# A change to a kernel

A Trainium2 kernel in raw Bass. Each change is traced through the code before it is run; then its result is given, and at the end why.

## The inputs

From the reference program:

~~~python
D_MODEL = 1024
BATCH = 1
SEQ = 1024
DEPTH = 2
DEC_BATCH = 8
DEC_SEQ = 4
PAST_LEN = 512
PAGE_SIZE = 128
HEAD_DIM = 128
N_MIXERS = 2
DIL_GROUPS = ((128, 1), (512, 4), (2048, 16))
N_GROUPS = len(DIL_GROUPS)
HEADS_PER_GROUP = 4
N_HEADS_A = N_GROUPS * HEADS_PER_GROUP
WIDTH_A_QKV = N_HEADS_A * HEAD_DIM
WIDTH_A_OUT = HEADS_PER_GROUP * HEAD_DIM
N_MEM = 256
MEM_HEADS = 4
WIDTH_MEM = MEM_HEADS * HEAD_DIM
N_HEADS_B = 8
WIDTH_B = N_HEADS_B * HEAD_DIM
CONV_W = 4
CHUNK = 64
BRANCH_A = WIDTH_A_OUT + WIDTH_MEM
BRANCH_B = WIDTH_B + WIDTH_MEM
IN_A = 3 * WIDTH_A_QKV + WIDTH_MEM + BRANCH_A
IN_B = 3 * WIDTH_B + 2 * N_HEADS_B + WIDTH_MEM + BRANCH_B
N_LAYERS_A = (DEPTH + 1) // 2
N_LAYERS_B = DEPTH // 2
N_BUCKETS = 32
MAX_EXACT = N_BUCKETS // 2
MAX_DIST = 2048
EPS = 1e-6
NEG = -1e30
SCALE = HEAD_DIM ** -0.5
kernel_name = 'dilated_swa_gated_delta_hybrid_step'
_drawn_inputs = setup_inputs
def setup_inputs(seed: int = 0) -> dict:
    key = jax.random.key(seed)
    ks = iter(jax.random.split(key, 32))
    def nrm(shape, scale):
        return jax.random.normal(next(ks), shape, jnp.float32) * scale
    def win(g):
        return (N_LAYERS_A, DEC_BATCH, min(DIL_GROUPS[g][0], PAST_LEN), HEADS_PER_GROUP, HEAD_DIM)
    mem_shape = (DEPTH, DEC_BATCH, N_MEM, MEM_HEADS, HEAD_DIM)
    dt = jnp.exp(jax.random.uniform(next(ks), (N_LAYERS_B, N_HEADS_B), jnp.float32,
                                    math.log(1e-3), math.log(1e-1)))
    return {
        'x_prompt': nrm((BATCH, SEQ, D_MODEL), 1.0),
        'x_sample': nrm((DEC_BATCH, DEC_SEQ, D_MODEL), 1.0),
        'cache_win_k0': nrm(win(0), 1.0),
        'cache_win_v0': nrm(win(0), 1.0),
        'cache_win_k1': nrm(win(1), 1.0),
        'cache_win_v1': nrm(win(1), 1.0),
        'cache_win_k2': nrm(win(2), 1.0),
        'cache_win_v2': nrm(win(2), 1.0),
        'state_conv': nrm((N_LAYERS_B, DEC_BATCH, CONV_W - 1, 3 * WIDTH_B), 1.0),
        'state_delta': nrm((N_LAYERS_B, DEC_BATCH, N_HEADS_B, HEAD_DIM, HEAD_DIM), 0.1),
        'cache_mem_k': nrm(mem_shape, 1.0),
        'cache_mem_v': nrm(mem_shape, 1.0),
        'mem_prompt': nrm((BATCH, N_MEM, D_MODEL), 1.0),
        'norm_w': 1.0 + nrm((DEPTH, D_MODEL), 0.02),
        'final_norm_w': 1.0 + nrm((D_MODEL,), 0.02),
        'rel_bias': nrm((N_BUCKETS, N_HEADS_A), 0.5),
        'w_in_a': nrm((N_LAYERS_A, D_MODEL, IN_A), D_MODEL ** -0.5),
        'w_out_a': nrm((N_LAYERS_A, BRANCH_A, D_MODEL), BRANCH_A ** -0.5),
        'w_in_b': nrm((N_LAYERS_B, D_MODEL, IN_B), D_MODEL ** -0.5),
        'conv_w': nrm((N_LAYERS_B, CONV_W, 3 * WIDTH_B), CONV_W ** -0.5),
        'a_log': jnp.log(jax.random.uniform(next(ks), (N_LAYERS_B, N_HEADS_B), jnp.float32, 1.0, 16.0)),
        'dt_bias': jnp.log(jnp.expm1(dt)),
        'o_norm_w': 1.0 + nrm((N_LAYERS_B, HEAD_DIM), 0.02),
        'w_out_b': nrm((N_LAYERS_B, BRANCH_B, D_MODEL), BRANCH_B ** -0.5),
        'w_mem_kv': nrm((DEPTH, D_MODEL, 2 * WIDTH_MEM), D_MODEL ** -0.5),
    }
def setup_inputs(seed=0):
    import zlib
    import numpy as np
    out = dict(_drawn_inputs(seed))
    spreads = {}
    factors = {}
    for name, (base, spread) in spreads.items():
        noise = np.random.default_rng([zlib.crc32(name.encode()), seed]).standard_normal(out[name].shape)
        drawn = base * np.exp(spread * noise) if base else spread * noise
        out[name] = jnp.asarray(drawn.astype(out[name].dtype))
    for name, factor in factors.items():
        out[name] = (out[name] * factor).astype(out[name].dtype)
    return out
~~~

## The kernel

This version passes the check below. Parts that the changes do not touch are left out, as marked.

~~~python
import math
from contextlib import ExitStack
import numpy as np
import concourse.bass as bass
from concourse import mybir
from concourse.alu_op_type import AluOpType as ALU
F32 = mybir.dt.float32
ACT = mybir.ActivationFunctionType
AX = mybir.AxisListType.X
P = 128
D = 1024
KD = D // P
SEQ = 1024
NT = SEQ // P
NB, DT = 8, 4
NS = NB * DT
TOK = SEQ + NS
E = 128
H = 4
# ... lines 20 to 22 left out
HB = 8
WB = HB * E
NMEM = 256
CW = 4
NBUCKET = 32
EPS = 1e-6
NEG = -1e30
SCALE = E ** -0.5
OW = E + 2
PART = TOK // 3
TAIL = SEQ - 2 * PART
RING = 4
# ... lines 35 to 45 left out
def shape_constants():
# ... lines 47 to 65 left out
    mats = [np.eye(P), j <= i, np.ones((P, P)),
# ... lines 67 to 76 left out
    mats = np.stack([np.asarray(m, np.float32) for m in mats], 1)
# ... lines 78 to 81 left out
(M_SCUM, M_SONE, M_SGE, M_SGT, M_SBLK, M_HSEL) = range(M_LEV + LEVELS, M_LEV + LEVELS + 6)
NMATS = M_HSEL + 1
def after(eng, sem, value):
    if not isinstance(value, int) or value > 0:
        eng.wait_ge(sem, value)
class Chain:
    def __init__(self, nc, eng, name):
        self.eng, self.sem, self.n = eng, nc.alloc_semaphore(name), 0
    def __call__(self, ins):
        self.n += 1
        ins.then_inc(self.sem, 1)
        self.eng.wait_ge(self.sem, self.n)
class Ring:
    def __init__(self, nc, tile, block_of):
        self.slots, self.block_of, self.begun = tile, block_of, 0
        self.loaded = [nc.alloc_semaphore(f"weights_loaded{i}") for i in range(RING)]
        self.used = nc.alloc_semaphore("weights_used")
    def load(self, sp, end):
        for b in range(self.begun, end):
            after(sp, self.used, b - RING + 1)
            sp.dma_start(self.slots[:, b % RING, :, :],
                         self.block_of(b).rearrange("(k p) c -> p k c", p=P)).then_inc(self.loaded[b % RING], 16)
        self.begun = max(self.begun, end)
    def wait(self, pe, b):
        pe.wait_ge(self.loaded[b % RING], 16 * (b // RING + 1))
def build(nc, ins, outs):
    (x_prompt, x_sample, ck0, cv0, ck1, cv1, ck2, cv2, state_conv, state_delta, cmk, cmv, mem_prompt,
     norm_w, final_w, rel_bias, w_in_a, w_out_a, w_in_b, conv_w, a_log, dt_bias, o_norm_w, w_out_b,
     w_mem, c_toep, c_samp, c_mats) = ins
# ... lines 111 to 120 left out
    at = [0]
    def take(*shape, rows=P):
        n = int(np.prod(shape))
        v = sb[0:rows, at[0]:at[0] + n]
        at[0] += n
        assert at[0] <= size, at
        if len(shape) == 2:
            v = v.rearrange("p (a b) -> p a b", b=shape[1])
        elif len(shape) == 3:
            v = v.rearrange("p (a b c) -> p a b c", b=shape[1], c=shape[2])
        return v
    mats = take(NMATS, P)
    mat = lambda m: mats[:, m, :]
    ident = mat(M_ID)
    hT_at = at[0]
    hT = take(KD, TOK)
    brT = take(12, TOK)
    NMB = 8
# ... lines 139 to 165 left out
    ring = Ring(nc, take(RING, KD, P), weight_block)
    mkT = take(2 * H, NMEM)
    mv = take(4, H * E)
# ... lines 169 to 172 left out
    bias_s = take(6, P)
    stat = take(64)
    epsc = take(1)
    rbase = at[0]
    bank = [nc.alloc_psum_tensor(f"bank{i}", [P, 512], F32) for i in range(8)]
    copies = nc.alloc_semaphore("copies")
    stored = {n: nc.alloc_semaphore(f"stored_{n}") for n in (
        "mem", "kv", "new_rows", "x1", "state", "conv", "sample_states0", "sample_states1", "y0", "y1")}
    w_out_in = [nc.alloc_semaphore(f"w_out_in{l}") for l in range(2)]
    phase_sems = []
    def sem(name):
        phase_sems.append(nc.alloc_semaphore(name))
        return phase_sems[-1]
    def phase_over():
        nc.clear_and_free_semaphores(list(phase_sems))
        phase_sems.clear()
        nc.all_engine_barrier()
    at[0] = rbase
# ... lines 191 to 194 left out
    b2 = take(H, P)
    ocomb = take(NT, P)
    wcomb = take(4, 3 * NT)
    og = [brT[:, 8 + g, 0:NT * OW].rearrange("p (a b) -> p a b", b=OW) for g in range(3)]
    ow = brT[:, 11, 0:NT * OW].rearrange("p (a b) -> p a b", b=OW)
    tabs_in = brT[0:33, 4:8, :].rearrange("p a b -> p (a b)")
    c_tp, c_sp = tabs_in[:, 0:9 * P], tabs_in[:, 9 * P:33 * P]
    relx = brT[0:33, 8, 0:12]
    memT = take(KD, 2, P)
    vT_m = take(2, NMEM)
# ... lines 205 to 324 stand in the diff
        pool.wait_ge(b2_set, 1)
        pool.wait_ge(tab_copied, 16)
        pool.dma_start(b01[:, :, :], bass.AP(toep.tensor, P - 1, [[3 * P - 1, P], [P * 3 * P, 2 * H], [1, 256]])
                       ).then_inc(tab_in, 16)
        for r in range(2):
# ... lines 330 to 344 stand in the diff
        @block.tensor
        def _(pe):
            def turn(b):
                pe.wait_ge(mem_ev, b + 1)
# ... lines 349 to 403 stand in the diff
    def permuted(v, g, u):
        if g != 1:
            return v[:, u * P:(u + 1) * P]
        o = 512 * (u // 4) + u % 4
        return v[:, o:o + 4 * P - 3:4]
    wide = lambda g, u: g == 3 or (g == 0 and u > 0) or (g == 1 and u >= 4)
    kprev = lambda g, u: u - 1 if g == 0 else u - 4
    m1_ev, m1_tr, m1_tev = (sem(f"mem1_{n}") for n in ("read", "turned", "turned_read"))
    (pj_done, pj_read, sc_done, sc_read, mx_done, p_done, p_norm, t_done, t_read, pv_done, o_read,
     og_out, og_in, comb_w, comb_e, comb_o) = (sem(n) for n in (
# ... lines 414 to 419 left out
    PARTS = [(j, k) for j in range(1, 9) for k in range(KD)]
# ... lines 421 to 425 left out
    def ended_beside(g, u):
        return [j for j, k in parts_beside(g, u) if k == KD - 1]
    with nc.Block() as block:
        @block.sync
        def _(sp):
            ring.load(sp, B0 + 6)
            for s in range(NSTAGE):
                h, g = s // 4, s % 4
                e0 = EBASE[g] + 56 * h
                if g < 3:
                    sp.wait_ge(t_read, e0 + (6, 6, 8)[g])
                    for src, dst in ((ktok, (pk0, pk1, pk2)[g]), (vtok, (pv0, pv1, pv2)[g])):
                        d = dst[0, 0, :, h, :]
                        if g == 0:
                            sp.dma_start(d, src[:, NT - 1, :]).then_inc(kv_out, 16)
                        elif g == 1:
                            sp.dma_start(d.rearrange("(i r) e -> i r e", r=4), src[:, 4:8, :]).then_inc(kv_out, 16)
                        else:
                            for r in range(2):
                                sp.dma_start(d.rearrange("(i a r) e -> r i a e", a=8, r=2)[r],
                                             src[64 * r:64 * r + 64, :, :]).then_inc(kv_out, 16)
# ... lines 447 to 472 left out
        def _(pe):
            def piece(s, j, ks=range(KD)):
                i, part_ = j // 3, j % 3
                b = 3 * s + i
                if ks[0] == 0:
                    if part_ == 0:
                        ring.wait(pe, B0 + b)
# ... lines 480 to 483 left out
                if ks[-1] == KD - 1:
                    m.then_inc(pj_done if part_ < 2 else ring.used, 1)
# ... lines 486 to 489 left out
            def mem_block(b):
                ring.wait(pe, BM + b)
                after(pe, m1_ev, b - 1)
                for k in range(KD):
                    m = nc.tensor.matmul(bank[b % 2][:, 0:NMEM], ring.slots[:, (BM + b) % RING, k, :], memT[:, k, :, :],
                                         start=k == 0, stop=k == KD - 1)
                m.then_inc(ring.used, 1)
            def mem_turn(b):
                pe.wait_ge(m1_ev, b + 1)
                after(pe, m1_tev, b)
                src = mkT[:, H + b, :] if b < 4 else vT_m[:, b % 2]
# ... lines 501 to 582 left out
        def _(act):
            def piece(s, j):
# ... lines 585 to 593 left out
                else:
                    act.wait_ge(ring.used, B0 + b + 1)
                n = PART if part_ < 2 else TAIL
                src, dst = bank[part_][:, 0:n], qkv[:, s % 2, i, part_ * PART:part_ * PART + n]
                if g == 2:
                    src = src.rearrange("e (i r) -> e i r", r=16)
                    dst = qkv[:, s % 2, i, 0:SEQ].rearrange("e (r i) -> e i r", r=16)[:, part_ * PART // 16:
                                                                                         (part_ * PART + n) // 16]
                m = nc.scalar.activation(dst, src, f)
                if part_ == 2:
                    if g < 3:
                        dst = (qs, ks, vs)[i][:, g, h * NS:(h + 1) * NS]
                    else:
                        dst = (qms[:, h * NS:(h + 1) * NS], zs[:, h, :], zs[:, H + h, :])[i]
                    m = nc.scalar.activation(dst, bank[2][:, TAIL:PART], f)
                m.then_inc(pj_read, 1)
            def exps(s, u):
# ... lines 611 to 616 left out
                else:
                    o = ow if g else og[0]
                    nm, l = o[:, u, E:E + 1], o[:, u, E + 1:E + 2]
                nc.scalar.activation(pr[:, x % 2, c:256], sS[:, x % 2, c:256], ACT.Exp, bias=nm,
                                     accum_out=l).then_inc(p_done, 1)
            for j in range(9):
                piece(0, j)
            for s in range(NSTAGE):
# ... lines 625 to 627 left out
                for u in range(8):
# ... lines 629 to 634 left out
                    if more:
                        for j in ended_beside(s % 4, u):
                            piece(s + 1, j)
                    else:
                        act.wait_ge(ring.used, BM + u + 1)
                        if u >= 4:
                            after(act, m1_tr, u - 1)
                        nc.scalar.copy(mkT[:, H + u, :] if u < 4 else vT_m[:, u % 2], bank[u % 2][:, 0:NMEM]
                                       ).then_inc(m1_ev, 1)
# ... lines 644 to 652 stand in the diff
            def top(s, u):
                g, x, h = s % 4, unit(s, u), s // 4
                c = 0 if wide(g, u) else P
                dve.wait_ge(sc_done, x + 1)
                after(dve, p_done, x - 1)
                if g == 3:
                    i = nc.vector.tensor_scalar(sS[:, x % 2, :], sB[x % 2][:, 0:256], SCALE, None, ALU.mult)
                else:
                    bias = b2[:, h, :] if g == 2 else b01[:, g * H + h, c:256]
                    i = nc.vector.scalar_tensor_tensor(out=sS[:, x % 2, c:256], in0=sB[x % 2][:, c:256], scalar=SCALE,
                                                       in1=bias, op0=ALU.mult, op1=ALU.add)
                i.then_inc(sc_read, 1)
                dve.wait_ge(sc_read, x + 1)
                nm = stat[:, u:u + 1] if g == 3 else (ow if g else og[0])[:, u, E:E + 1]
                nc.vector.reduce_max(nm, sS[:, x % 2, c:256], axis=AX, negate=True).then_inc(mx_done, 1)
            def normed(s, u):
                g, x, h = s % 4, unit(s, u), s // 4
                if g == 3:
                    dve.wait_ge(p_done, x + 1)
                    own(nc.vector.reciprocal(stat[:, 16 + u:17 + u], stat[:, 8 + u:9 + u]))
                    nc.vector.tensor_scalar(pr[:, x % 2, :], pr[:, x % 2, :], stat[:, 16 + u:17 + u], None,
# ... lines 674 to 688 left out
            def weights(h):
# ... lines 690 to 702 left out
                own(nc.vector.tensor_tensor(r, wcomb[:, 2, 0:NT], wcomb[:, 2, NT:2 * NT], ALU.add))
                own(nc.vector.tensor_tensor(r, r, wcomb[:, 2, 2 * NT:3 * NT], ALU.add))
                own(nc.vector.reciprocal(m, r))
# ... lines 706 to 708 left out
            def mem_turned(b):
                dve.wait_ge(m1_tr, b + 1)
                dst = (mk_tok if b < 4 else mv)[:, 2:4, (b % 4) * E:(b % 4 + 1) * E]
                nc.vector.tensor_copy(dst, bank[2][:, 0:NMEM].rearrange("p (c e) -> p c e", e=E)).then_inc(m1_tev, 1)
            for s in range(NSTAGE):
                h, g = s // 4, s % 4
                e = EBASE[g] + 56 * h
                if g < 3:
                    after(dve, kv_out, 16 * (8 * h + (0, 2, 4)[g]))
                    for t in range(4):
                        turned(e + t, vtok[:, 2 * t:2 * t + 2, :])
                    for t, u in enumerate(((6, 4) if g == 0 else (4, 6) if g == 1 else (0, 2, 4, 6))):
                        turned(e + 4 + t, ktok[:, u:u + 2, :])
                if g == 2:
# ... lines 723 to 728 stand in the diff
                        probs_turned(s, u - 1)
                    normed(s, u)
                    if u:
                        outputs(s, u - 1)
                    if u and s == NSTAGE - 1:
                        mem_turned(u - 1)
                    if g == 3 and u == 4:
                        weights(h)
                probs_turned(s, 7)
                if s == NSTAGE - 1:
                    mem_turned(7)
                outputs(s, 7)
                if g == 3:
                    for t in range(4):
                        e = EBASE[3] + 56 * h + 8 + t
                        dve.wait_ge(t_done, e + 1)
                        nc.vector.tensor_tensor(brT[:, h, t * 256:(t + 1) * 256], tB[e % 2][:, 0:256],
                                                qkv[:, s % 2, 1, t * 256:(t + 1) * 256], ALU.mult).then_inc(t_read, 1)
# ... lines 747 to 752 stand in the diff
                pool.wait_ge(comb_w, 2 * h + 2)
                after(pool, t_read, EBASE[4] * h)
                w = lambda g: wcomb[:, 2, g * NT:(g + 1) * NT].unsqueeze(2).to_broadcast([P, NT, E])
                own(nc.gpsimd.tensor_tensor(ocomb[:, :, :], og[0][:, :, 0:E], w(0), ALU.mult))
                own(nc.gpsimd.tensor_tensor(og[1][:, :, 0:E], og[1][:, :, 0:E], w(1), ALU.mult))
                own(nc.gpsimd.tensor_tensor(og[2][:, :, 0:E], og[2][:, :, 0:E], w(2), ALU.mult))
                own(nc.gpsimd.tensor_tensor(ocomb[:, :, :], ocomb[:, :, :], og[1][:, :, 0:E], ALU.add))
                nc.gpsimd.tensor_tensor(ocomb[:, :, :], ocomb[:, :, :], og[2][:, :, 0:E], ALU.add).then_inc(comb_o, 1)
    phase_over()
    def win_sources(c0, c1, c2):
        flat = lambda a: (lambda b: a[0, b].rearrange("t h e -> t (h e)"))
        f0, f1, f2 = flat(c0), flat(c1), flat(c2)
        tiles = [(f0, 0, None)]
        for t in range(DT):
            tiles.append((lambda b, t=t: f1(b)[t:PAST - 3 + t:4], 1, t))
        tiles.append((lambda b: f2(b).rearrange("(c r) e -> r c e", r=16)[0:DT], 2, None))
        return tiles
# ... lines 770 to 776 left out
    tiles = [[(b, c) for g in range(nset) for b in range(NB) for c in range(len(kc_)) if kc_[c][1] == g]
# ... lines 778 to 800 left out
    at[0] = rbase + 8 * D
# ... lines 802 to 805 left out
    xs, wb, junk, xo = take(2, D), take(D), take(D), take(2, D)
# ... lines 807 to 829 left out
        _, g, ts = SETS[a][0][c]
        return Z[a][g][:, b if ts is None else b * DT + ts, h * NS:(h + 1) * NS]
    rows = lambda n: P if n < NT else NS
    BY0, BT0, BK0, BS, BV = 0, 2, 4, 6, 7
    ldc = [sem(f"wa_cache_loaded{i}") for i in range(NC)]
    krd = [sem(f"wa_turn_read{i}") for i in range(2)]
    ldx = [sem(f"wa_x_loaded{i}") for i in range(2)]
    (zz, qz, ktd, nsd, nev, std, ssr, smx, sexp, sn, ptv, vd, oc, ob) = (
        sem(f"wa_{n}") for n in ("zeroed", "queries_spread", "turned", "new_scores", "new_read", "scores", "scores_read",
                                 "max", "exp", "softmax", "probs_spread", "values", "sums_copied", "sample_out"))
    (w_in, yd, ya, sq, root, nm, tr, eva, evv, spd, spr) = (sem(f"wa_{n}") for n in (
# ... lines 841 to 852 left out
    with nc.Block() as block:
        @block.sync
        def _(sp):
            loads = [(a, i, kv) for kv in range(2) for a, i in order]
            def load(n):
                a, i, kv = loads[n]
                b, c = tiles[a][i]
                if n >= NC:
                    pa, pi, pkv = loads[n - NC]
                    if pkv == 0:
                        sp.wait_ge(ktd, turns[("key", pa, pi)] + 1)
                    else:
                        sp.wait_ge(vd, nth[(pa, pi)] + 1)
                sp.dma_start(kc[:, n % NC, :], SETS[a][kv][c][0](b)).then_inc(ldc[n % NC], 16)
            late = [k for k in range(8) if k not in WO_EARLY]
            for n in range(NC):
                load(n)
                if n < len(late):
                    k = late[n]
                    sp.dma_start(wo[:, k, :], w_out_a[0][k * P:(k + 1) * P]).then_inc(w_out_in[0], 16)
            for n in range(NC, len(loads)):
                load(n)
        @block.gpsimd
        def _(pool):
            def x_load(n):
                if n >= 2:
                    pool.wait_ge(nm, n - 1)
                    pool.wait_ge(xout, 16 * (n - 1))
                pool.dma_start(xs[0:rows(n), n % 2], x0_of(n)).then_inc(ldx[n % 2], 16)
            def store(n):
                pool.wait_ge(ya, 2 * (n + 1))
                pool.dma_start(x1[n * P:n * P + rows(n)], xs[0:rows(n), n % 2]).then_inc(xout, 16)
# ... lines 885 to 890 left out
            pool.dma_start(wb, norm_w[1].unsqueeze(0).to_broadcast([P, D])).then_inc(w_in, 16)
# ... lines 892 to 894 left out
            for src, dsts in ((kn, (sk0, sk1, sk2)), (vn, (sv0, sv1, sv2))):
                for g in range(3):
                    m = dsts[g].shape[2]
                    for h in range(H):
                        pool.dma_start(dsts[g][0, :, m - DT:m, h, :], src[g][h * NS:(h + 1) * NS, :]).then_inc(outd, 16)
# ... lines 900 to 904 left out
        def _(pe):
# ... lines 906 to 944 left out
            def sample_step(t):
                kind, a, i = steps[t]
# ... lines 947 to 971 left out
            def sums_turned(a):
                pe.wait_ge(oc, a + 1)
                nc.tensor.transpose(turn_bank(("sum", a, 0))[:, 0:P], osum, ident).then_inc(ktd, 1)
            def x_turned(n):
# ... lines 976 to 979 left out
                for k in range(KD):
                    i = nc.tensor.transpose(bank[BT0 + k // 4][:, (k % 4) * r:(k % 4 + 1) * r],
                                            xo[0:r, n % 2, k * P:(k + 1) * P], ident[0:r, 0:r])
                    if k % 4 == 3:
                        i.then_inc(tr, 1)
# ... lines 985 to 1018 left out
        def _(act):
            def squared(n):
                r = rows(n)
                act.wait_ge(ya, 2 * (n + 1))
                if not n:
                    act.wait_ge(mem_out, 64)
                nc.scalar.activation(junk[0:r], xs[0:r, n % 2], ACT.Square, accum_out=stat[0:r, n:n + 1]).then_inc(sq, 1)
                act.wait_ge(sq, n + 1)
                nc.scalar.activation(stat[0:r, 16 + n:17 + n], stat[0:r, n:n + 1], ACT.Sqrt,
                                     scale=1.0 / D, bias=epsc[0:r]).then_inc(root, 1)
            def evacuate(n):
                act.wait_ge(tr, 2 * n + 1)
                r = rows(n)
                nc.scalar.copy(hT[:, 0:4, tok_cols(n)], bank[BT0][:, 0:4 * r].rearrange("p (k r) -> p k r", r=r)
                               ).then_inc(eva, 1)
            for t in range(LAST):
                s = steps[t] if t < len(steps) else None
                if s and s[0] == "key" and turns[s] % 2 == 0:
# ... lines 1037 to 1039 left out
                    nc.scalar.copy(kT[:, 0, :], bank[BK0][:, :]).then_inc(krd[0], 1)
# ... lines 1041 to 1051 left out
            for half in range(2):
                act.wait_ge(spd, half + 1)
                nc.scalar.copy(junk[:, half * 512:(half + 1) * 512], bank[BY0 + half][:, :]).then_inc(spr, 1)
# ... lines 1055 to 1058 left out
        def _(dve):
            own = Chain(nc, dve, "wa_dve")
            def add(n, half):
# ... lines 1062 to 1067 left out
                nc.vector.tensor_tensor(xs[0:r, n % 2, c], y[0:r, :], xs[0:r, n % 2, c], ALU.add).then_inc(ya, 1)
            def normed(n):
                r = rows(n)
                dve.wait_ge(root, n + 1)
                own(nc.vector.reciprocal(stat[0:r, 32 + n:33 + n], stat[0:r, 16 + n:17 + n]))
                if not n:
                    dve.wait_ge(w_in, 16)
                    dve.wait_ge(mem_out, 64)
                after(dve, tr, 2 * (n - 1))
                nc.vector.scalar_tensor_tensor(out=xo[0:r, n % 2], in0=xs[0:r, n % 2], scalar=stat[0:r, 32 + n:33 + n],
                                               in1=wb[0:r], op0=ALU.mult, op1=ALU.mult).then_inc(nm, 1)
            def evacuate(n):
                dve.wait_ge(tr, 2 * n + 2)
                r = rows(n)
                nc.vector.tensor_copy(hT[:, 4:8, tok_cols(n)], bank[BT0 + 1][:, 0:4 * r]
                                      .rearrange("p (k r) -> p k r", r=r)).then_inc(evv, 1)
# ... lines 1084 to 1102 left out
            def probs_spread(a):
                for part_ in range(2 - a):
# ... lines 1105 to 1108 left out
                    for k in range(n):
                        src = b[:, k * P:(k + 1) * P]
# ... lines 1111 to 1175 left out
    at[0] = rbase
# ... lines 1177 to 1189 left out
    S = take(2, P)
# ... lines 1191 to 1215 left out
        def _(sp):
            sp.wait_ge(wz, 1)
            sp.dma_start(wba[:, :, 0:16], w_in_b[0][:, 3 * WB:3 * WB + 2 * HB].rearrange("(k p) c -> p k c", p=P)).then_inc(gin, 16)
            sp.dma_start(ad[:, 0, :], a_log.to_broadcast([P, HB])).then_inc(gin, 16)
            sp.dma_start(ad[:, 1, :], dt_bias.to_broadcast([P, HB])).then_inc(gin, 16)
            sp.dma_start(wrow, conv_w[0].rearrange("w (b p) -> (w b) p", p=P)).then_inc(gin, 16)
            sp.dma_start(crow, state_conv[0].rearrange("b w c -> (b w) c")).then_inc(gin, 16)
            with nc.allow_non_contiguous_dma(reason="128 words, once"):
                sp.dma_start(onw, o_norm_w.rearrange("a e -> e a")).then_inc(gin, 16)
            ring.load(sp, B1 + RING)
            sp.wait_ge(stored["x1"], 16 * (NT + 1))
            sp.wait_ge(stored["new_rows"], 16 * 6 * H)
# ... lines 1228 to 1254 left out
        def _(pool):
            nc.gpsimd.memset(wba, 0.0).then_inc(wz, 1)
        @block.scalar
        def _(act):
            act.wait_ge(gin, 96)
            nc.scalar.activation(ad[:, 0, :], ad[:, 0, :], ACT.Exp)
            act.wait_ge(gpd, 2)
            act.wait_ge(gpr, 1)
            nc.scalar.copy(gate_rows[1], bank[6][:, 0:384]).then_inc(gpr, 1)
            act.wait_ge(gev, 1)
            nc.scalar.activation(gt[2], gt[1], ACT.Exp, scale=-1.0).then_inc(ge, 1)
            act.wait_ge(ge, 1)
            nc.scalar.activation(gt[3], gt[2], ACT.Ln, bias=1.0).then_inc(ge, 1)
            act.wait_ge(gev, 3)
            nc.scalar.activation(beta, lbeta, ACT.Exp)
            nc.scalar.activation(eg, gc, ACT.Exp)
            nc.scalar.activation(egl, gl, ACT.Exp)
            nc.scalar.activation(eglu, eglu, ACT.Exp)
            nc.scalar.activation(ekd, ekd, ACT.Exp).then_inc(ge, 1)
# ... lines 1274 to 1380 left out
    RQ, RK, LK, NC_, KD_, BI, RW, SO = range(8)
# ... lines 1382 to 1390 left out
    slots = [(1, 2)] * 4 + [(1, 1)] * 12
# ... lines 1392 to 1401 left out
    with nc.Block() as block:
        @block.sync
        def _(sp):
            def state_away(h):
                readout(sp, 2 * h + 1, f"su{NT - 1}")
                sp.dma_start(p_delta[0, 0, h], S[:, 0, :]).then_inc(s_out, 16)
            for b in range(3 * HB):
                if b % 3 == 2 and b // 3 >= 3:
                    state_away(b // 3 - 3)
                ring.load(sp, B1 + b + 1)
            state_away(HB - 3)
            ring.load(sp, B2 + RING)
            state_away(HB - 2)
            state_away(HB - 1)
            sp.wait_ge(s_out, 16 * HB)
# ... lines 1417 to 1535 left out
        def _(act):
# ... lines 1537 to 1570 left out
            def exps(G, name, buf, lo):
                readout(act, G, name)
                for n, c in enumerate(range(*GR[G % 2])):
                    i = nc.scalar.activation(buf[:, lo + n, :], buf[:, lo + n, :], ACT.Exp,
                                             bias=hd[:, G // 2 % 2, BI, c:c + 1])
                i.then_inc(exd, 1)
            def chunk_step(g, s):
# ... lines 1578 to 1586 left out
                elif x == "c":
# ... lines 1588 to 1590 left out
                    nc.scalar.activation(junk_s, o_sb[:, c, :], ACT.Square, scale=w[:, RQ, c:c + 1],
                                         accum_out=w[:, SO, c:c + 1]).then_inc(sqo, 1)
# ... lines 1593 to 1630 left out
        def _(dve):
            own = Chain(nc, dve, "b_dve")
            stepped = [0]
            def conv(g, i, w):
# ... lines 1635 to 1640 left out
                src = xpad[:, i, gr * 512 + w:gr * 512 + w + 512]
                dst = qkvT[:, h % 2, i, gr * 512:(gr + 1) * 512]
# ... lines 1643 to 1785 left out
        def _(pool):
# ... lines 1787 to 1790 left out
            def samples(h, i):
                b = i * HB + h
                xs = xpad_s[:, i, :].rearrange("p (b w) -> p b w", w=7)
# ... lines 1794 to 1847 left out
    at[0] = rbase
# ... lines 1849 to 1862 left out
    with nc.Block() as block:
        @block.sync
        def _(sp):
            for o, k0 in WB_EARLY:
                for k in range(2):
                    sp.dma_start(sb[:, o + k * D:o + (k + 1) * D], w_out_b[0][(k0 + k) * P:(k0 + k + 1) * P]
                                 ).then_inc(w_out_in[1], 16)
            ring.load(sp, B2 + 4 * H)
            sp.wait_ge(ncr, 6)
            sp.dma_start(p_conv[0, 0].rearrange("w (b p) -> w b p", p=P), conv_rows[0:3]).then_inc(nco, 16)
            sp.dma_start(s_conv[0].rearrange("b w (k p) -> (b w) k p", p=P), conv_rows[3:27]).then_inc(nco, 16)
            sp.wait_ge(nco, 32)
# ... lines 1875 to 1927 left out
        def _(act):
            def piece(s, j):
# ... lines 1930 to 1937 left out
                if i == 0:
                    if part_ == 0:
                        after(act, or2, 8 * (s - 1))
                    dst, dst_s = mq[:, s % 2, cs], qms[:, s * NS:(s + 1) * NS]
                elif i == 1:
                    dst, dst_s = zm[:, s % 2, cs], zs[:, HB + s, :]
                else:
                    if part_ == 0:
                        after(act, zo2, 2 * (s - 2) + i - 1)
                    dst, dst_s = zo[:, s % 2, i - 2, cs], zs[:, 2 * s + i - 2, :]
# ... lines 1948 to 1954 left out
            for s in range(H):
                more = s + 1 < H
                for u in range(8):
# ... lines 1958 to 1960 left out
                    nc.scalar.activation(pr2[:, x % 2, :], sS2[:, x % 2, :], ACT.Exp, bias=st2[:, u:u + 1],
                                         accum_out=st2[:, 8 + u:9 + u]).then_inc(ex2, 1)
# ... lines 1963 to 1966 left out
        def _(dve):
# ... lines 1968 to 1972 left out
            def normed(s, u):
# ... lines 1974 to 2005 left out
        def _(pool):
            for s in range(H):
                for i in range(2):
                    pool.wait_ge(pr2d, NP2 * s + 3 * (i + 3))
                    v = brT[:, 2 * s + i, 0:SEQ]
                    nc.gpsimd.tensor_tensor(v, v, zo[:, s % 2, i, 0:SEQ], ALU.mult).then_inc(zo2, 1)
# ... lines 2012 to 2015 left out
    at[0] = rbase + 8 * D
    stq, snew, vex = take(3, 4, P), take(2, 4, P), take(2, 4, P)
    sq = take(2, 256)
# ... lines 2019 to 2021 left out
    at[0] = WB_EARLY[1][0] + 2 * D
    MTs = take(2, P)
    at[0] = hT_at
    xs, wb, junk = take(2, D), take(D), take(D)
# ... lines 2026 to 2053 left out
    rows = lambda o: NS if tile_of[o] == NT else P
# ... lines 2055 to 2066 left out
    (w_in, yd, ya, sq_x, root, nm, spd, spr) = (sem(f"wb_{n}") for n in (
        "norm_w_in", "y_done", "y_added", "squared", "root", "normed", "sample_parts", "sample_parts_read"))
# ... lines 2069 to 2130 left out
            def x_load(o):
                if o >= 2:
                    pool.wait_ge(yo[o % 2], 16 * (o // 2))
                pool.dma_start(xs[0:rows(o), o % 2], x1_of(tile_of[o])).then_inc(ldx[o % 2], 16)
# ... lines 2135 to 2314 left out
                        nc.tensor.transpose(turn_bank(("sum", 0))[:, 0:P], osum, ident).then_inc(ktd, 1)
# ... lines 2316 to 2534 left out
        def _(sp):
            sp.wait_ge(copies, 16 * NCOPY)
# ... lines 2537 to 2559 left out
~~~

## The check

Each version is built for the chip and then run in the instruction-level simulator with its race detector on. The run must end, and the outputs must be finite and agree with the reference within bounds. A version can fail by a data race, a semaphore race, a deadlock, NaN or inf, wrong values, a read of memory that it has not written, or a refusal by the build. The simulator fills memory that was never written with NaN and refuses most reads of bytes that still belong to an earlier tile.

## Change 1, to the kernel above

~~~diff
--- before.py
+++ after.py
@@ -205,120 +205,58 @@
     mk_tok = take(4, H * E)
     wo_a = sb[:, rbase:rbase + 8 * D].rearrange("p (k c) -> p k c", c=D)
     WO_EARLY = (0, 1, 2, 7)
-    at[0] = rbase
-    tr_t = take(9, P)[0:H]
-    tr_s = take(24, P)[0:H]
-    const_in, tab_in = nc.alloc_semaphore("const_in"), nc.alloc_semaphore("tab_in")
+    const_in, tab_in, mats_in = (nc.alloc_semaphore(n) for n in ("const_in", "tab_in", "mats_in"))
     NTAB = 3 + H
     def copy_cache(pool, src, dst, n, drop):
         for b in range(0, NB, 2):
             pool.dma_start(dst[0, b:b + 2, 0:n - drop].rearrange("b t h e -> b (t h e)"),
                            src[0, b:b + 2, drop:n].rearrange("b t h e -> b (t h e)")).then_inc(copies, 16)
     NCOPY = 6 * NB // 2
-    def norm_phase(tag, base, tiles, load, weight, dest):
-        at[0] = base
-        xs, xn, wb, junk = take(3, D), take(2, D), take(D), take(D)
-        loaded = [sem(f"{tag}x_loaded{i}") for i in range(3)]
-        eps_set = sem(f"{tag}eps_set")
-        w_in, sq, root, normed, tr, ev_a, ev_v = (sem(f"{tag}{n}") for n in (
-            "w_in", "sq", "root", "normed", "tr", "ev_a", "ev_v"))
-        N = len(tiles)
-        nn = [sum(t[1] for t in tiles[:n + 1]) for n in range(N)]
-        src = lambda n: xn[:, n % 2] if tiles[n][1] else xs[:, n % 3]
-        with nc.Block() as block:
-            @block.sync
-            def _(sp):
-                sp.dma_start(mats[:, 0:1, :], c_mats[:, 0:P].rearrange("p (m c) -> p m c", c=P)).then_inc(w_in, 16)
-                sp.dma_start(wb, weight.unsqueeze(0).to_broadcast([P, D])).then_inc(w_in, 16)
-                for n, (rows, _) in enumerate(tiles):
-                    after(sp, tr, 2 * (n - 2))
-                    sp.dma_start(xs[0:rows, n % 3], load(n)).then_inc(loaded[n % 3], 16)
-                ring.load(sp, 2)
-                sp.dma_start(mats[:, 1:, :], c_mats[:, P:].rearrange("p (m c) -> p m c", c=P)).then_inc(const_in, 16)
-                sp.dma_start(c_tp, c_toep).then_inc(const_in, 16)
-                sp.dma_start(c_sp, c_samp).then_inc(const_in, 16)
-                ring.load(sp, RING)
-            @block.scalar
-            def _(act):
-                def evacuate(n):
-                    act.wait_ge(tr, 2 * n + 1)
-                    r = tiles[n][0]
-                    nc.scalar.copy(dest(n, 0), bank[2 * (n % 2)][:, 0:4 * r].rearrange("p (k r) -> p k r", r=r)
-                                   ).then_inc(ev_a, 1)
-                act.wait_ge(eps_set, 1)
-                for n, (rows, norm) in enumerate(tiles):
-                    if norm:
-                        act.wait_ge(loaded[n % 3], 16 * (n // 3 + 1))
-                        nc.scalar.activation(junk[0:rows], xs[0:rows, n % 3], ACT.Square,
-                                             accum_out=stat[0:rows, n:n + 1]).then_inc(sq, 1)
-                        act.wait_ge(sq, nn[n])
-                        nc.scalar.activation(stat[0:rows, 16 + n:17 + n], stat[0:rows, n:n + 1], ACT.Sqrt,
-                                             scale=1.0 / D, bias=epsc[0:rows]).then_inc(root, 1)
-                    if n:
-                        evacuate(n - 1)
-                evacuate(N - 1)
-            @block.vector
-            def _(dve):
-                own = Chain(nc, dve, f"{tag}dve")
-                nc.vector.memset(epsc, EPS).then_inc(eps_set, 1)
-                def evacuate(n):
-                    dve.wait_ge(tr, 2 * n + 2)
-                    r = tiles[n][0]
-                    nc.vector.tensor_copy(dest(n, 4), bank[2 * (n % 2) + 1][:, 0:4 * r]
-                                          .rearrange("p (k r) -> p k r", r=r)).then_inc(ev_v, 1)
-                dve.wait_ge(w_in, 32)
-                for n, (rows, norm) in enumerate(tiles):
-                    if norm:
-                        dve.wait_ge(root, nn[n])
-                        own(nc.vector.reciprocal(stat[0:rows, 32 + n:33 + n], stat[0:rows, 16 + n:17 + n]))
-                        after(dve, tr, 2 * (n - 1))
-                        nc.vector.scalar_tensor_tensor(out=xn[0:rows, n % 2], in0=xs[0:rows, n % 3],
-                                                       scalar=stat[0:rows, 32 + n:33 + n], in1=wb[0:rows],
-                                                       op0=ALU.mult, op1=ALU.mult).then_inc(normed, 1)
-                    if n:
-                        evacuate(n - 1)
-                evacuate(N - 1)
-            @block.tensor
-            def _(pe):
-                pe.wait_ge(w_in, 32)
-                for n, (rows, norm) in enumerate(tiles):
-                    if norm:
-                        pe.wait_ge(normed, nn[n])
-                    else:
-                        pe.wait_ge(loaded[n % 3], 16 * (n // 3 + 1))
-                    after(pe, ev_a, n - 1)
-                    after(pe, ev_v, n - 1)
-                    for k in range(KD):
-                        i = nc.tensor.transpose(bank[2 * (n % 2) + k // 4][:, (k % 4) * rows:(k % 4 + 1) * rows],
-                                                src(n)[0:rows, k * P:(k + 1) * P], ident[0:rows, 0:rows])
-                        if k % 4 == 3:
-                            i.then_inc(tr, 1)
     def part_in(k, part_):
         return hT[:, k, part_ * PART:(part_ + 1) * PART]
     def tok_cols(n):
         return slice(n * P, min((n + 1) * P, TOK))
+    XT = NT + 1
+    TILES = [XT, XT + 1] + list(range(XT))
+    rows_in = lambda n: NS if n == NT else P
     def dest_in(n, k):
-        return hT[:, k:k + 4, tok_cols(n)] if n <= NT else memT[:, k:k + 4, n - NT - 1, :]
+        return hT[:, k:k + 4, tok_cols(n)] if n < XT else memT[:, k:k + 4, n - XT, :]
     def load_in(n):
         if n < NT:
             return x_prompt[0, n * P:(n + 1) * P]
         if n == NT:
             return x_sample.rearrange("b t d -> (b t) d")
-        return mem_prompt[0, (n - NT - 1) * P:(n - NT) * P]
-    norm_phase("in_", rbase, [(P, 1)] * NT + [(NS, 1), (P, 0), (P, 0)], load_in, norm_w[0], dest_in)
-    phase_over()
-    mem_ev, mem_tr, mem_tev = (sem(n) for n in ("mem_ev", "mem_tr", "mem_tev"))
+        return mem_prompt[0, (n - XT) * P:(n - XT + 1) * P]
+    at[0] = rbase
+    xs, wb, junk = take(NT + 3, D), take(D), take(D)
+    assert at[0] <= rbase + 13600
+    tr_words = brT[0:H, 0:4, :].rearrange("p a b -> p (a b)")
+    tr_t = tr_words[:, 0:9 * P].rearrange("p (a b) -> p a b", b=P)
+    tr_s = tr_words[:, 9 * P:33 * P].rearrange("p (a b) -> p a b", b=P)
+    FRONT = [("tile", XT), ("tile", XT + 1), ("block", 0), ("block", 1), ("tile", 0), ("tile", 1), ("block", 2),
+             ("table", 0), ("tile", 2), ("table", 1), ("tile", 3), ("table", 2), ("block", 3), ("table", 3),
+             ("tile", 4), ("table", 4), ("tile", 5), ("table", 5), ("block", 4), ("table", 6), ("tile", 6),
+             ("table", 7), ("tile", 7), ("tile", 8), ("table", 8), ("block", 5), ("block", 6), ("block", 7)]
+    x_in = [sem(f"in_x_loaded{n}") for n in range(NT + 3)]
+    (eps_set, id_in, w_in, sq, root, normed, tr, ev_a, ev_v, mem_ev, mem_tr, mem_tev, rel_in, rel_set, tab_mm) = (
+        sem(f"in_{n}") for n in ("eps_set", "ident", "w_in", "sq", "root", "normed", "tr", "ev_a", "ev_v", "mem_read",
+                                 "mem_turned", "mem_turned_read", "rel_in", "rel_set", "table_mm"))
+    tab_row, tab_out = nc.alloc_semaphore("table_row"), nc.alloc_semaphore("table_out")
+    tab_copied, b2_set = nc.alloc_semaphore("table_copied"), nc.alloc_semaphore("b2_set")
     mem_out = stored["mem"]
-    rel_in, rel_set, tab_mm, tab_row, tab_out, b2_set = (sem(n) for n in (
-        "rel_in", "rel_set", "table_mm", "table_row", "table_out", "b2_set"))
-    tab_copied = nc.alloc_semaphore("table_copied")
-    def tables_in(pool):
+    def mem_rows_out(sp, l):
+        for dst, src in ((p_mk, mk_tok), (p_mv, mv)):
+            sp.dma_start(dst[l, 0].rearrange("(c p) h e -> p c (h e)", p=P),
+                         src[:, 2 * l:2 * l + 2, :]).then_inc(mem_out, 16)
+    def tables_out(pool):
         pool.wait_ge(tab_row, 9)
         pool.dma_start(toep_rows.rearrange("(g h) c -> h g c", h=H),
                        tr_t.rearrange("h (g a) b -> h g (a b)", g=3)).then_inc(tab_out, 16)
         pool.dma_start(sampb.rearrange("h t c -> h (t c)"), tr_s.rearrange("h a b -> h (a b)")).then_inc(tab_out, 16)
+    def tables_in(pool):
         pool.wait_ge(tab_out, 32)
         pool.dma_start(toep, toep_rows.unsqueeze(1).to_broadcast([3 * H, P, 3 * P])).then_inc(tab_copied, 16)
+        nc.gpsimd.memset(b2[:, :, :], NEG).then_inc(b2_set, 1)
         for h in range(H):
             pool.dma_start(bias_s[h * NS:(h + 1) * NS].rearrange("p g c -> p (g c)"),
                            sampb[h].unsqueeze(0).to_broadcast([NB, DT, 6 * P])).then_inc(tab_in, 16)
@@ -330,15 +268,34 @@
             pool.dma_start(b2[64 * r:64 * r + 64, :, 64 * r:64 * r + 64],
                            bass.AP(toep.tensor, 2 * H * P * 3 * P + 63,
                                    [[3 * P - 1, 64], [P * 3 * P, H], [1, 64]])).then_inc(tab_in, 16)
-    def mem_rows_out(sp, l):
-        for dst, src in ((p_mk, mk_tok), (p_mv, mv)):
-            sp.dma_start(dst[l, 0].rearrange("(c p) h e -> p c (h e)", p=P),
-                         src[:, 2 * l:2 * l + 2, :]).then_inc(mem_out, 16)
     with nc.Block() as block:
         @block.sync
         def _(sp):
+            def x_load(n):
+                sp.dma_start(xs[0:rows_in(n), n], load_in(n)).then_inc(x_in[n], 16)
+            sp.dma_start(mats[:, 0:1, :], c_mats[:, 0:P].rearrange("p (m c) -> p m c", c=P)).then_inc(id_in, 16)
+            x_load(XT)
+            x_load(XT + 1)
+            ring.load(sp, 2)
+            x_load(0)
+            sp.dma_start(wb, norm_w[0].unsqueeze(0).to_broadcast([P, D])).then_inc(w_in, 16)
+            x_load(1)
+            ring.load(sp, 3)
             sp.wait_ge(rel_set, 1)
             sp.dma_start(relx[0:NBUCKET, :], rel_bias).then_inc(rel_in, 16)
+            sp.dma_start(c_tp, c_toep).then_inc(const_in, 16)
+            x_load(2)
+            x_load(3)
+            ring.load(sp, 4)
+            sp.dma_start(c_sp, c_samp).then_inc(const_in, 16)
+            x_load(4)
+            x_load(5)
+            ring.load(sp, 5)
+            x_load(6)
+            x_load(7)
+            x_load(8)
+            ring.load(sp, NMB + 2)
+            sp.dma_start(mats[:, 1:, :], c_mats[:, P:].rearrange("p (m c) -> p m c", c=P)).then_inc(mats_in, 16)
             ring.load(sp, NMB + RING)
             sp.wait_ge(mem_tev, 8)
             mem_rows_out(sp, 0)
@@ -349,55 +306,119 @@
                 after(pe, mem_tev, b - 1)
                 src = mkT[:, b, :] if b < 4 else vT_m[:, b % 2]
                 for c in range(2):
-                    i = nc.tensor.transpose(bank[2 + b % 2][:, c * P:(c + 1) * P], src[:, c * P:(c + 1) * P], ident)
+                    i = nc.tensor.transpose(bank[6][:, 256 * (b % 2) + c * P:256 * (b % 2) + (c + 1) * P],
+                                            src[:, c * P:(c + 1) * P], ident)
                 i.then_inc(mem_tr, 1)
-            def tables():
-                pe.wait_ge(const_in, 48)
-                pe.wait_ge(rel_in, 16)
-                for m in range(9):
-                    g = m if m < 3 else (m - 3) // 2
-                    rhs = c_tp[:, m * 3 * P:(m + 1) * 3 * P] if m < 3 else c_sp[:, (m - 3) * 512:(m - 2) * 512]
-                    after(pe, tab_row, m - 3)
-                    nc.tensor.matmul(bank[4 + m % 4][0:H, 0:rhs.shape[1]], relx[:, g * H:(g + 1) * H], rhs,
-                                     start=True, stop=True).then_inc(tab_mm, 1)
-            for b in range(NMB):
-                if b == 2:
-                    tables()
+            def tile(n):
+                r, x = rows_in(n), TILES.index(n)
+                if n < XT:
+                    pe.wait_ge(normed, n + 1)
+                else:
+                    pe.wait_ge(x_in[n], 16)
+                after(pe, ev_a, x - 1)
+                after(pe, ev_v, x - 1)
+                for k in range(KD):
+                    i = nc.tensor.transpose(bank[2 * (x % 2) + k // 4][:, (k % 4) * r:(k % 4 + 1) * r],
+                                            xs[0:r, n, k * P:(k + 1) * P], ident[0:r, 0:r])
+                    if k % 4 == 3:
+                        i.then_inc(tr, 1)
+            def table(m):
+                if m == 0:
+                    pe.wait_ge(rel_in, 16)
+                    pe.wait_ge(const_in, 32)
+                g = m if m < 3 else (m - 3) // 2
+                rhs = c_tp[:, m * 3 * P:(m + 1) * 3 * P] if m < 3 else c_sp[:, (m - 3) * 512:(m - 2) * 512]
+                after(pe, tab_row, m)
+                nc.tensor.matmul(bank[7][0:H, 0:rhs.shape[1]], relx[:, g * H:(g + 1) * H], rhs,
+                                 start=True, stop=True).then_inc(tab_mm, 1)
+            def mem_block(b):
+                if b == 0:
+                    pe.wait_ge(ev_a, 2)
+                    pe.wait_ge(ev_v, 2)
                 ring.wait(pe, b)
                 after(pe, mem_ev, b - 1)
                 for k in range(KD):
-                    i = nc.tensor.matmul(bank[b % 2][:, 0:NMEM], ring.slots[:, b % RING, k, :],
+                    i = nc.tensor.matmul(bank[4 + b % 2][:, 0:NMEM], ring.slots[:, b % RING, k, :],
                                          memT[:, k, :, :], start=k == 0, stop=k == KD - 1)
                 i.then_inc(ring.used, 1)
                 if b:
                     turn(b - 1)
+            pe.wait_ge(id_in, 16)
+            for kind, n in FRONT:
+                if kind == "tile":
+                    tile(n)
+                elif kind == "table":
+                    table(n)
+                else:
+                    mem_block(n)
             turn(NMB - 1)
         @block.scalar
         def _(act):
-            for b in range(NMB):
-                act.wait_ge(ring.used, b + 1)
-                if b >= 4:
-                    after(act, mem_tr, b - 1)
-                dst = mkT[:, b, :] if b < 4 else vT_m[:, b % 2]
-                nc.scalar.copy(dst, bank[b % 2][:, 0:NMEM]).then_inc(mem_ev, 1)
+            def rooted(n):
+                r = rows_in(n)
+                act.wait_ge(x_in[n], 16)
+                nc.scalar.activation(junk[0:r], xs[0:r, n], ACT.Square, accum_out=stat[0:r, n:n + 1]).then_inc(sq, 1)
+                act.wait_ge(sq, n + 1)
+                nc.scalar.activation(stat[0:r, 16 + n:17 + n], stat[0:r, n:n + 1], ACT.Sqrt,
+                                     scale=1.0 / D, bias=epsc[0:r]).then_inc(root, 1)
+            act.wait_ge(eps_set, 1)
+            for kind, n in FRONT:
+                if kind == "tile":
+                    if n + 2 < XT:
+                        rooted(n + 2)
+                    x = TILES.index(n)
+                    r = rows_in(n)
+                    act.wait_ge(tr, 2 * x + 1)
+                    nc.scalar.copy(dest_in(n, 0), bank[2 * (x % 2)][:, 0:4 * r].rearrange("p (k r) -> p k r", r=r)
+                                   ).then_inc(ev_a, 1)
+                elif kind == "block":
+                    if n < 2:
+                        rooted(n)
+                    act.wait_ge(ring.used, n + 1)
+                    if n >= 4:
+                        after(act, mem_tr, n - 1)
+                    dst = mkT[:, n, :] if n < 4 else vT_m[:, n % 2]
+                    nc.scalar.copy(dst, bank[4 + n % 2][:, 0:NMEM]).then_inc(mem_ev, 1)
+        @block.vector
+        def _(dve):
+            own = Chain(nc, dve, "in_dve")
+            def norm(n):
+                r = rows_in(n)
+                dve.wait_ge(root, n + 1)
+                own(nc.vector.reciprocal(stat[0:r, 32 + n:33 + n], stat[0:r, 16 + n:17 + n]))
+                if not n:
+                    dve.wait_ge(w_in, 16)
+                nc.vector.scalar_tensor_tensor(out=xs[0:r, n], in0=xs[0:r, n], scalar=stat[0:r, 32 + n:33 + n],
+                                               in1=wb[0:r], op0=ALU.mult, op1=ALU.mult).then_inc(normed, 1)
+            def mem_turned(b):
+                dve.wait_ge(mem_tr, b + 1)
+                dst = (mk_tok if b < 4 else mv)[:, 0:2, (b % 4) * E:(b % 4 + 1) * E]
+                nc.vector.tensor_copy(dst, bank[6][:, 256 * (b % 2):256 * (b % 2) + NMEM]
+                                      .rearrange("p (c e) -> p c e", e=E)).then_inc(mem_tev, 1)
+            nc.vector.memset(epsc, EPS).then_inc(eps_set, 1)
+            nc.vector.memset(relx, NEG).then_inc(rel_set, 1)
+            for kind, n in FRONT:
+                if kind == "tile":
+                    if n == XT + 1:
+                        norm(0)
+                    elif n < NT:
+                        norm(n + 1)
+                    x = TILES.index(n)
+                    r = rows_in(n)
+                    dve.wait_ge(tr, 2 * x + 2)
+                    nc.vector.tensor_copy(dest_in(n, 4), bank[2 * (x % 2) + 1][:, 0:4 * r]
+                                          .rearrange("p (k r) -> p k r", r=r)).then_inc(ev_v, 1)
+                elif kind == "table":
+                    dve.wait_ge(tab_mm, n + 1)
+                    w = 3 * P if n < 3 else 512
+                    dst = tr_t[:, 3 * n:3 * n + 3, :] if n < 3 else tr_s[:, n - 3:24:6, :]
+                    nc.vector.tensor_copy(dst, bank[7][0:H, 0:w].rearrange("h (a b) -> h a b", b=P)).then_inc(tab_row, 1)
+                elif n:
+                    mem_turned(n - 1)
+            mem_turned(NMB - 1)
         @block.gpsimd
         def _(pool):
-            tables_in(pool)
-        @block.vector
-        def _(dve):
-            nc.vector.memset(relx, NEG).then_inc(rel_set, 1)
-            nc.vector.memset(b2[:, :, :], NEG).then_inc(b2_set, 1)
-            for m in range(9):
-                dve.wait_ge(tab_mm, m + 1)
-                n = 3 * P if m < 3 else 512
-                dst = tr_t[:, 3 * m:3 * m + 3, :] if m < 3 else tr_s[:, m - 3:24:6, :]
-                nc.vector.tensor_copy(dst, bank[4 + m % 4][0:H, 0:n].rearrange("h (a b) -> h a b", b=P)
-                                      ).then_inc(tab_row, 1)
-            for b in range(NMB):
-                dve.wait_ge(mem_tr, b + 1)
-                dst = (mk_tok if b < 4 else mv)[:, 0:2, (b % 4) * E:(b % 4 + 1) * E]
-                nc.vector.tensor_copy(dst, bank[2 + b % 2][:, 0:NMEM].rearrange("p (c e) -> p c e", e=E)
-                                      ).then_inc(mem_tev, 1)
+            tables_out(pool)
     phase_over()
     ENT = (14, 14, 16, 12)
     EBASE = (0, 14, 28, 44, 56)
@@ -644,9 +665,6 @@
         @block.vector
         def _(dve):
             own = Chain(nc, dve, "dve_a")
-            dve.wait_ge(tab_in, 16 * NTAB)
-            for g in range(3):
-                own(nc.vector.tensor_tensor(bias_s[:, 2 * g + 1, :], bias_s[:, 2 * g + 1, :], mat(M_SBLK), ALU.add))
             def turned(e, dst, w=256, lo=0):
                 dve.wait_ge(t_done, e + 1)
                 nc.vector.tensor_copy(dst, tB[e % 2][:, lo:lo + w]).then_inc(t_read, 1)
@@ -723,6 +741,13 @@
                     dve.wait_ge(og_out, 16 * (4 * h + 2))
                 if g == 1:
                     after(dve, og_out, 16 * 4 * h)
+                if s == 0:
+                    dve.wait_ge(tab_in, 16 * NTAB)
+                if s == 1:
+                    dve.wait_ge(mats_in, 16)
+                    for t in range(3):
+                        own(nc.vector.tensor_tensor(bias_s[:, 2 * t + 1, :], bias_s[:, 2 * t + 1, :], mat(M_SBLK),
+                                                    ALU.add))
                 for u in range(8):
                     top(s, u)
                     if u:
@@ -747,6 +772,7 @@
         @block.gpsimd
         def _(pool):
             own = Chain(nc, pool, "pool_a")
+            tables_in(pool)
             for h in range(H):
                 copy_cache(pool, *((ck1, sk1, 512, DT), (cv1, sv1, 512, DT), (ck0, sk0, 128, DT),
                                    (cv0, sv0, 128, DT))[h])
~~~

### Trace

1. Hunks in order.
 - Hunk 1 removes `norm_phase`, its block and one `phase_over()`. It puts tiles, memory blocks and tables into one `FRONT` list. `xs` becomes 11 slots at `rbase`, normed in place. `tr_t`/`tr_s` move to `brT[0:H, 0:4]`. `mats_in` is split from `const_in`. The `b2` memset moves to Pool inside `tables_in`.
 - Hunk 2 gives SP the new load order.
 - Hunk 3 sets the banks: tiles 0-3, blocks 4-5, turns in the two halves of bank 6, tables in bank 7.
 - Hunks 4 and 5 move the `tab_in` wait and the `M_SBLK` adds into stages 0 and 1.
 - Hunk 6 calls `tables_in(pool)` in the attention block.

2. Space and overlap. `take(NT + 3, D), take(D), take(D)` is 11264 + 1024 + 1024 = 13312 words, under the asserted 13600. Does it reach `memT`, which the same block writes? The lines placing buffers before `b2` are left out, so the address of `memT` is unseen; 13600 looks like that border. `tr_words` is 4 x 1056 = 4224 words, and 9P + 24P = 4224. `tabs_in` uses rows 4:8 and `relx` row 8, so all three are disjoint.

3. Do the first trips deadlock? PE: tile 9 (x=0, banks 0,1), then tile 10 (x=1, banks 2,3), neither needing `normed`. Block 0 waits `ev_v` 2. DVE runs `norm(0)` before evacuating tile 10, so it needs `root` 1. ACT evacuates tile 10 on `tr` 3, then at block 0 runs `rooted(0)` before `act.wait_ge(ring.used, 1)`. That supplies `root` 1 and the cycle is broken.
 A middle trip, tile 4: ACT runs `rooted(6)`, whose load follows `ring.load(sp, 5)`, needing `used` 1 from block 0. DVE runs `norm(5)`, rooted at tile 3.
 The last, tile 8: `norm(8)` was done at tile 7.

4. Ring: b=4 waits `used` 1; b=5..9 wait 2..6; b=10, 11 wait 7, 8. Block 7 brings `used` to 8. PE takes block 4 after SP has issued that load, and x8 is loaded before b=5. Every wait has a supplier.

5. Norm data. `sq` is waited before the Sqrt and `root` follows it, so ACT's read of `xs` has ended before DVE overwrites it. The reciprocal is closed by `own`. Input and output of the scalar_tensor_tensor are the same elements, both in SBUF, start partition 0. PE waits `normed` n+1. No hazard.

6. Tile banks: `after(pe, ev_a, x - 1)` and the same on `ev_v`. For x=2 this means one evacuation on each side, which frees banks 0 and 1. Within a tile ACT reads the first bank on `tr` 2x+1 while PE writes the other. Blocks: b=2 waits `mem_ev` 1, which frees bank 4. Tables: `after(pe, tab_row, m)` empties bank 7 before each write.

7. Turns. PE writes `bank[6][:, 256 * (b % 2) + c * P: ...]` behind `pe.wait_ge(mem_ev, b + 1)` and `after(pe, mem_tev, b - 1)`. DVE reads `bank[6][:, 256 * (b % 2):...]` behind `mem_tr` b+1. Bytes alternate, but the bank is the same, on all 128 partitions. `mem_tev >= b-1` says that turn b-2 was read; it says nothing of turn b-1. The removed code alternated `bank[2 + b % 2]`, for which that wait was enough. The Trainium skill, PSUM page, says a TensorE write and a VectorE read in one bank and quadrant collide even at disjoint columns, so ordering must go by bank.

8. Does something else order the pair?
 - Turn 1 against read 0: tile 1 waits `normed` 2, which DVE issues after `mem_turned(0)`; VectorE is strict FIFO, so that is ordered.
 - Turn 2: the `tab_row` waits of table 1 onward follow `mem_turned(1)`.
 - Turn 3: table 4 waits `tab_row` 4, so table 3's copy, after `mem_turned(2)`, has finished.
 - Turn 4: table 8 waits `tab_row` 8, beyond `mem_turned(3)`.
 
 The tail `("block", 5), ("block", 6), ("block", 7)` has no tile or table after block 5. Turn 5 waits `mem_ev` 6 and `mem_tev` 4, while read 4 signals `mem_tev` 5. ACT's own waits are `used` and `mem_tr`, never `mem_tev`. The pair is unordered, though the eight matmuls of block 6 separate it in time.

9. Last trip. After block 7's matmuls PE issues turn 6, then at once the final `turn(NMB - 1)`. Turn 7 waits `mem_ev` 8 and `mem_tev` 6. ACT's copy of block 7 needs `used` 8, already reached before turn 6 starts, and `mem_tr` 6. So that copy can run beside turn 6. DVE starts reading turn 6 from columns 0:256 of bank 6 when `mem_tr` reaches 7. At about that time `mem_ev` 8 can arrive and PE writes columns 256:512 of bank 6. No matmuls stand between. By the skill's figures the ACT copy and the DVE copy each take some 0.4 microseconds, so real overlap is plausible, not only formal.

10. Tables across the barrier. `tables_out` issues DMAs that read `brT` rows 0:4. DVE's first printed write to `brT[:, h]` follows its `tab_in` wait, and `tables_in` waits `tab_out` 32 before issuing those loads. `tab_in` gets 4 + 1 + 2 = 7 increments, and NTAB = 7. The `b2` memset precedes its DMAs through `b2_set`. `top(0, 0)` comes after the wait, so the biases are ready.

11. `mats_in` is first waited at stage 1 on DVE. A use of other matrices earlier in the left-out attention lines cannot be seen; the printed ones use `ident`, covered by `id_in`. `rel_in`, `w_in`, `id_in` and all 11 `x_in` are waited in their block before the clear. The non-phase semaphores are not cleared.

12. Weighing. Schedules, counts and the table hand-off close. What stays open is bank 6: PE's turn 7 against DVE's read of turn 6, and likewise turns 5 and 6, with no semaphore ordering by bank. The bytes are disjoint, so a checker going only by bytes would let it through; one that goes by bank should report it in the first block. The forecast is a PSUM bank conflict.

Verdict before the run: it fails with a data race (chance of passing: 37 in 100).

### Result

The version failed with a data race.

~~~text
PsumBankConflict: PSUM bank conflict (core 0): PE WRITE(bank6) and the earlier DVE READ(bank6) both use PSUM bank 6, partitions 0-31, and nothing orders them: the earlier instruction is DVE instruction #45 and engine PE is only synchronized with DVE instructions through #41.
Prior Instruction I-513 : DVE TensorCopy wait:S[in_mem_turned]>=5 out=[dt.float32@arena_set+29568:[[52900, 128], [512, 2], [1, 128]]] in=[dt.float32@bank6_set:[[512, 128], [1, 256]]]  update:S[in_mem_turned_read]++1
Current Instruction I-322 :  PE Matmult wait:S[in_mem_turned_read]>=4 out=[dt.float32@bank6_set+256:[[512, 128], [1, 128]]] in=[dt.float32@arena_set:[[52900, 128], [1, 128]], dt.float32@arena_set+50017:[[52900, 128], [1, 128]]] start_tensor_calc=True stop_tensor_calc=True is_transpose=True tile_size=(128, 128) tile_position=(0, 0) 
~~~

## Trying a fix

Step 8 found this. DVE's `in_mem_turned` >= 5 marks read 4 of `bank6`; PE's `in_mem_turned_read` >= 4 marks turn 5, writing `bank6` from column 256. Each turn must wait for the preceding read: `after(pe, mem_tev, b)`.

~~~diff
--- before.py
+++ after.py
@@ -304,5 +304,5 @@
             def turn(b):
                 pe.wait_ge(mem_ev, b + 1)
-                after(pe, mem_tev, b - 1)
+                after(pe, mem_tev, b)
                 src = mkT[:, b, :] if b < 4 else vT_m[:, b % 2]
                 for c in range(2):
~~~

Turn b now follows read b-1, so no PE write meets a DVE read in bank 6, turns 6 and 7 included. The new risk is a cycle: turn b is issued after block b+1's matmuls, while DVE performs read b-1 at its block b entry, needing only earlier PE work, so the wait has a supplier. The other bank waits match their alternation. A second fault may hide in left-out attention lines, such as an early use of the late matrices. Chance of passing: 85 in 100.

The patched version passed the check.

The pass confirms the waits: no bank conflict, deadlock or second fault appeared, though the patched version was not run on a chip. The patch cures the fault by putting each PE write to bank 6 behind the read before it. It rules out the overlap of turns 5 to 7 with the preceding read, which one bank does not allow; turns 1 to 4 were ordered already. Turn 7 is an exception to the try's account of the issue order: it follows turn 6, as there is no block 8, and read 6, which it awaits, needs only turn 6. The printed `after(pe, m1_tev, b)` already has this form for one bank.

## Why change 1 failed

By the PSUM page of the Trainium skill, two engines must be ordered by bank and quadrant, even at disjoint columns. Before the change turns alternated `bank[2 + b % 2]`, so the wait with `b - 1` was enough. The change put all turns in `bank[6]` and kept that wait. A real overlap raises `PSUM_COLLISION` and corrupts reads; no block's matmuls stand between turn 6 and turn 7, so harm on a chip is likely (not run).

The trace in hindsight. The forecast was right, and by the true cause. Steps 7 and 8 decided it: the first set the wait against the shared bank, and the second named the unordered pair. Step 8's account of why turns 1 to 4 are ordered recounts correctly. Step 9's turn 7 against read 6 is a later instance of the same fault, and the patched version's wait orders it too.

The result settles step 12's doubt whether the checker goes by bank or by bytes: by bank. Step 2's border at 13600 was a guess on left-out lines, and step 11 left other uses of the matrices open. The patched version's pass shows that neither did harm in the simulator.

To carry over. When a double buffer over two PSUM banks is folded into two halves of one bank, check that each PE write is ordered, by its own wait or through other waits, after the read of the immediately preceding turn. Follow the sequence to its tail, where unrelated waits may no longer supply that order.
